# A change to a kernel

A Trainium2 kernel in raw Bass. Each change is traced through the code before it is run; then its result is given, and at the end why.

## The inputs

From the reference program:

~~~python
D_MODEL = 1024
BATCH = 1
SEQ = 256
DEPTH = 2
N_HEADS = 8
N_KV_HEADS = 2
HEAD_DIM = 64
ATTN_WIDTH = N_HEADS * HEAD_DIM
KV_WIDTH = N_KV_HEADS * HEAD_DIM
WINDOW = 128
BLOCK = 128
ROPE_DIM = HEAD_DIM // 4
ROPE_THETA = 500000.0
CONV_WIDTH = D_MODEL - ATTN_WIDTH
CONV_K = 3
MIX_WIDTH = ATTN_WIDTH + CONV_WIDTH
IN_WIDTH = ATTN_WIDTH + 2 * KV_WIDTH + 3 * CONV_WIDTH
SPLITS = (ATTN_WIDTH, ATTN_WIDTH + KV_WIDTH, ATTN_WIDTH + 2 * KV_WIDTH,
          ATTN_WIDTH + 2 * KV_WIDTH + CONV_WIDTH, ATTN_WIDTH + 2 * KV_WIDTH + 2 * CONV_WIDTH)
N_EXPERT_GROUPS = 4
EXPERTS_PER_GROUP = 8
N_EXPERTS = N_EXPERT_GROUPS * EXPERTS_PER_GROUP
TOP_K = 2
D_EXPERT = 512
MOE_BLOCK = 256
EPS = 1e-6
NEG_INF = -1e30
HEAD_DIM_2 = 128
ATTN_WIDTH_2 = N_HEADS * HEAD_DIM_2
IDX_HEADS = 16
IDX_DIM = 64
TOPK_MAX = 256
Q_BLOCK = 128
D_RNN = 1408
RNN_BLOCKS = 16
RNN_BLOCK_DIM = D_RNN // RNN_BLOCKS
CONV_WIDTH_2 = 4
LRU_C = 8.0
ROPE_THETA_2 = 10000.0
NORM_EPS = 1e-6
def setup_inputs(seed=0):
    out = dict(first_inputs(seed))
    for name, value in second_inputs(seed + 1).items():
        if name != "x":
            out[name + "_2"] = value
    return out
def setup_inputs(seed=0):
    import zlib
    import numpy as np
    out = dict(_drawn_inputs(seed))
    spreads = {}
    factors = {'attn_sink': 8.0,
     'norm_conv_out': 3.192,
     'b_router_group': 6.436,
     'b_router_expert': 4.127,
     'norm_g_2': 2.76,
     'conv_b_2': 3.291,
     'b_rg_2': 8.0,
     'b_ig_2': 8.0,
     'final_g_2': 2.78}
    for name, (base, spread) in spreads.items():
        noise = np.random.default_rng([zlib.crc32(name.encode()), seed]).standard_normal(out[name].shape)
        drawn = base * np.exp(spread * noise) if base else spread * noise
        out[name] = __import__('jax').numpy.asarray(drawn.astype(out[name].dtype))
    for name, factor in factors.items():
        out[name] = (out[name] * factor).astype(out[name].dtype)
    return out
~~~

## The kernel

This version passes the check below. Parts that the changes do not touch are left out, as marked.

~~~python
from contextlib import ExitStack
import numpy as np
import concourse.bass as bass
from concourse import mybir
F32 = mybir.dt.float32
I32 = mybir.dt.int32
ALU = mybir.AluOpType
ACT = mybir.ActivationFunctionType
AX = mybir.AxisListType
P = 128
SEQ = 256
NT = SEQ // P
D = 1024
KD = D // P
DEPTH = 2
# ... lines 16 to 36 left out
IH = 16
ID = 64
TOPK = min(256, SEQ // 4)
RNN = 1408
RT = RNN // P
# ... lines 42 to 44 left out
TAPS2 = 4
Q2, K2, V2, GA2, IQ2 = 0, 1024, 2048, 3072, 4096
IK2 = IQ2 + IH * ID
XR2 = IK2 + ID + IH
GR2 = XR2 + RNN
# ... lines 50 to 52 left out
BETWEEN = 2 * DEPTH
SECOND = BETWEEN + 1
FINAL = SECOND + DEPTH
RING = 6
# ... lines 57 to 63 stand in the diff
NBP = len(BLOCK_PAIRS)
COLS = {}
_at = 0
for _name, _n in [("g_attn", 4), ("g_conv", 4), ("conv1", 12), ("conv2", TAPS2 * RT), ("conv2_b", RT),
                  ("b_rg", RT), ("b_ig", RT), ("lam", RT)]:
# ... lines 69 to 76 left out
               [("out1", 0)], [("out1", 1)]]
OUT1 = [(0, 0, 1), (0, 1, 1), (0, 0, 0), (0, 1, 0), (1, 0, 1), (1, 0, 0), (1, 1, 1), (1, 1, 0)]
# ... lines 79 to 86 stand in the diff
        for h in range(HEADS):
            names += [("S1", layer, h + 1)] if h + 1 < HEADS else []
            names += [("PT1", layer, h)]
            names += [(g, layer, j) for g, j in BESIDE_HEAD[h]]
# ... lines 91 to 105 stand in the diff
        names += [("gr", layer, j) for j in range(6)]
        names += [("S2", layer, 0), ("ga", layer, 0)]
# ... lines 108 to 116 left out
TILE = psum_tiles()
assert len(TILE) == max(TILE.values()) + 1
# ... lines 119 to 132 left out
    def settle(self):
        if self.last is not None:
            self.eng.wait_ge(*self.last)
def program(nc, x_in, cols_in, rows_in, rope1_in, gains_in, router_in, w_in, w_out, w_gate, w_up, w_down,
            positions, w_in2, w_lru, w_oa, w_or, w_o, out, upto=99):
    with ExitStack() as ctx:
        def sem(name):
            return ctx.enter_context(nc.semaphore(name))
# ... lines 141 to 143 left out
        hT = ctx.enter_context(nc.sbuf_tensor("hT", [P, KD, SEQ], F32))
        ident = ctx.enter_context(nc.sbuf_tensor("ident", [P, P], F32))
        ones = ctx.enter_context(nc.sbuf_tensor("ones", [P, P], F32))
        zeros = ctx.enter_context(nc.sbuf_tensor("zeros", [P, P], F32))
        before = ctx.enter_context(nc.sbuf_tensor("before", [P, P], F32))
# ... lines 149 to 212 left out
        xr = carve("b2", RT, SEQ + TAPS2 - 1)
        xc = carve("b2", RT, SEQ)
# ... lines 215 to 238 left out
        psum_full = [sem(f"psum_full_{b}") for b in range(BANKS)]
        psum_read = [sem(f"psum_read_{b}") for b in range(BANKS)]
        x_loaded = [sem(f"x_loaded_{t}") for t in range(NT)]
# ... lines 242 to 247 left out
        own_dve = sem("dve_steps")
# ... lines 249 to 253 left out
        h_ready = sem("h_ready")
# ... lines 255 to 272 left out
        moe = [{n: sem(f"moe{l}_{n}") for n in ["picked", "wpicked", "full4", "full5", "full6", "full7", "read4", "read5",
                                                "read6", "read7", "silu", "scattered", "dve", "act", "x_ready"]}
               for l in range(DEPTH)]
        roped2 = sem("roped2")
        conv2_done = sem("conv2_done")
# ... lines 278 to 288 left out
        sig_ready = sem("sig_ready")
# ... lines 290 to 295 stand in the diff
            eng.wait_ge(psum_full[TILE[name] % BANKS], uses(name))
        def emptied(eng, name):
            eng.wait_ge(psum_read[TILE[name] % BANKS], uses(name))
        def col(layer, name, k, rows_=slice(0, P)):
            a, n = COLS[name]
            return cols[rows_, layer, a + k:a + k + 1]
        SINK0 = DEPTH * ROUTER_W
        INV0 = SINK0 + DEPTH * HEADS
# ... lines 304 to 306 left out
            return 32 if j == RING else 16
# ... lines 308 to 316 stand in the diff
                     + [("in", GA2, 512), ("in", GA2 + 512, 512)]
                     + [("in", MB2, 512), ("or", 0, 256), ("or", 256, 256)]
                     + [("in", MB2 + 512, 512), ("or", 512, 256), ("or", 768, 256)]
# ... lines 320 to 330 stand in the diff
        T_COMB, T_GU, T_NEXT, T_HID, T_OUT, PAIR_TILES = 0, 1, 3, 5, 6, 8
        MOE_TILES = 4 * PAIR_TILES
        PER_BANK = MOE_TILES // MOE_BANKS
# ... lines 334 to 343 left out
        def _(sp):
            for t in range(NT):
                sp.dma_start(x[:, t], x_in[t * P:(t + 1) * P]).then_inc(x_loaded[t], 16)
            for dst, src in ((rows[:], rows_in), (cols[:], cols_in), (pos_i[:], positions)):
                sp.dma_start(dst, src).then_inc(consts_loaded, 16)
            def left_by_experts(layer, slot):
                m = piece_last(TURN - MOE_RING + slot)
                sp.wait_ge(moe[layer][f"full{4 + m % 4}"], last_turn * PER_BANK + (m // 4 + 1))
            def mixer(layer):
                for j, (kind, c0, n) in enumerate(MIX_PIECES):
                    slot = mixer_piece(j)
                    if j == RING:
                        full(sp, ("q", layer, 1))
# ... lines 357 to 360 left out
            def expert_piece(layer, e0, n):
# ... lines 362 to 369 left out
                sp.dma_start(dst, src[e]).then_inc(w_loaded[f"moe{layer}"][slot], 16)
            def experts(layer):
                for n in range(TURN):
                    if n < RING:
                        nm, last_tile = MIX_LAST[n + 1]
                        full(sp, (nm, layer, last_tile))
                    elif n < MOE_RING:
                        emptied(sp, ("out1", layer, 7))
                    else:
                        m = piece_last(n - MOE_RING)
                        sp.wait_ge(moe[layer][f"full{4 + m % 4}"], m // 4 + 1)
                    expert_piece(layer, 0, n)
                sp.wait_ge(trips_ready, layer + 1)
                last = sp.value_load(trips_i[0:1, 1:2], min_val=GROUPS - 1, max_val=GROUPS * ROUNDS - 1)
                with sp.Fori(0, last) as i:
                    g = ((i + 1) % GROUPS) * PER_GROUP
                    for n in range(TURN):
                        m = piece_last((n - MOE_RING) % TURN)
                        sp.wait_ge(moe[layer][f"full{4 + m % 4}"],
                                   i * PER_BANK + (m // 4 + 1 + (PER_BANK if n >= MOE_RING else 0)))
                        expert_piece(layer, g, n)
                return last
# ... lines 392 to 414 left out
            for t in range(NT):
                sp.wait_ge(h_ready, NT * FINAL + t + 1)
# ... lines 417 to 419 left out
        def _(pool):
# ... lines 421 to 444 left out
            def inverse_rms(stage):
                for t in range(NT):
                    pool.wait_ge(mean_ready, NT * stage + t + 1)
                    inverse_root(stat[:, 2 + t:3 + t], stat[:, 4 + t:5 + t], 1)
            for layer in range(DEPTH):
                inverse_rms(2 * layer)
                pool.wait_ge(consts_loaded, 48)
                for f in range(4):
                    emptied(pool, ("u", layer, f))
                    S.settle()
                    S(pool.tensor_scalar(yc[:, f], cu[:, f, 0:SEQ], col(layer, "conv1", f), None, ALU.mult))
                    for tap in (1, 2):
                        S.settle()
                        S(pool.tensor_scalar(yc_t, cu[:, f, tap:tap + SEQ], col(layer, "conv1", 4 * tap + f), None,
# ... lines 459 to 462 left out
                for f in range(4):
                    emptied(pool, ("gb", layer, f))
                    S(pool.tensor_tensor(yc[:, f], yc[:, f], gb[:, f], ALU.mult), conv_out)
                emptied(pool, ("ss", layer, 0))
                inverse_root(stat[:, 8:12], stat[:, 12:16], 4)
                inverse_rms(2 * layer + 1)
                if layer + 1 < DEPTH:
                    full(pool, ("rank", layer, 0))
                    pool.dma_start(w_router[:, :, 0:ROUTER_W],
                                   router_in[layer + 1].rearrange("(k p) n -> p k n", p=P)).then_inc(router_loaded, 16)
            for stage in range(BETWEEN, FINAL + 1):
                inverse_rms(stage)
        @block.scalar
        def _(act):
            S = Steps(act, own_act)
            def load_gain(stage):
                if stage > 0:
                    act.wait_ge(h_ready, 2 * stage)
# ... lines 481 to 490 stand in the diff
                act.activation(dst, src, func, **kw).then_inc(psum_read[TILE[name] % BANKS], 1)
# ... lines 492 to 500 stand in the diff
                act.activation(lam_t[:, 1], lam_t[:, 0], ACT.Exp, scale=-1.0).then_inc(lam_exp, 1)
                act.wait_ge(angles_ready, 1)
# ... lines 503 to 513 stand in the diff
                for t in range(NT):
                    empty(("q", layer, t), qkv[:, t, 0:QW], bank(("q", layer, t))[:])
                for t in range(NT):
                    empty(("kv", layer, t), qkv[:, t, QW:], bank(("kv", layer, t))[:, 0:2 * KVW])
                def gate_tile(nm, j):
                    if nm in ("gc", "gb"):
                        empty((nm, layer, j), (gc if nm == "gc" else gb)[:, j], bank((nm, layer, j))[:, 0:SEQ])
                gate_tile("gc", 0)
                gate_tile("gc", 1)
                for j in range(2):
                    empty(("qkT", layer, j), qT1[:, 2 * j:2 * j + 2].rearrange("p a b -> p (a b)"),
                          bank(("qkT", layer, j))[:])
                empty(("qkT", layer, 2), kT1.rearrange("p a b -> p (a b)"), bank(("qkT", layer, 2))[:])
# ... lines 527 to 534 left out
                def convolved(f):
                    act.wait_ge(conv_out, 4 * layer + f + 1)
                    S(act.activation(sq[:, 4 + f], yc[:, f], ACT.Square))
                    S(act.activation(yT[:, 4 + f], yc[:, f], ACT.Copy, scale=col(layer, "g_conv", f)), conv_sq)
                exponentials(0)
                for hh in range(HEADS):
                    if hh == 6:
                        convolved(3)
                    empty(("PT1", layer, hh), pT1[:, hh % 2].rearrange("p a b -> p (a b)"),
# ... lines 544 to 551 left out
                    if hh % 2 == 1:
                        j = hh // 2
                        full(act, ("Y1", layer, j))
                        S(act.activation(sq[:, j], bank(("Y1", layer, j))[:, 0:SEQ], ACT.Square))
                        empty(("Y1", layer, j), yT[:, j], bank(("Y1", layer, j))[:, 0:SEQ], ACT.Copy,
                              scale=col(layer, "g_attn", j))
# ... lines 558 to 564 stand in the diff
                act.wait_ge(route_exp_in, 2 * layer + 2)
                act.activation(stat[:, 40:42], stat[:, 38:40], ACT.Exp).then_inc(route_exp_out, 1)
                if layer == DEPTH - 1:
                    full(act, ("rank", layer, 0))
                    act.dma_start(gain_second, gains_in[SECOND]).then_inc(gain_second_loaded, 16)
                empty(("gather", layer, 0), gathered(0, 0), bank(("gather", layer, 0))[:])
                act.wait_ge(trips_ready, layer + 1)
                n = act.value_load(trips_i[0:1, 0:1], min_val=GROUPS, max_val=GROUPS * ROUNDS)
                M = moe[layer]
                with act.Fori(0, n) as i:
                    def m_full(m):
                        act.wait_ge(M[f"full{4 + m % 4}"], i * PER_BANK + (m // 4 + 1))
                    def m_bank(m):
                        return banks[4 + m % 4]
                    for p in range(4):
# ... lines 580 to 588 left out
                        act.copy(gathered(1 - b, 0), m_bank(m)[:]).then_inc(M[f"read{4 + m % 4}"], 1)
                        m = m0 + T_HID
                        m_full(m)
                        act.copy(hidT[:, b], m_bank(m)[:]).then_inc(M[f"read{4 + m % 4}"], 1)
                        m = m0 + T_OUT
                        m_full(m)
                        act.copy(ysb[:, b, 0:512], m_bank(m)[:]).then_inc(M[f"read{4 + m % 4}"], 1)
            for t in range(NT):
                act.wait_ge(moe[DEPTH - 1]["x_ready"], t + 1)
                square(BETWEEN, t)
            for layer in range(DEPTH):
                stage = SECOND + layer
                for t in range(NT):
                    if layer == 0:
                        act.wait_ge(h_ready, NT * BETWEEN + t + 1)
# ... lines 604 to 615 stand in the diff
                        dst = (qT, kT, iqT)[c // 4]
                        pc, t = (c % 4) // 2, c % 2
                        empty(name, dst[:, 4 * pc:4 * pc + 4, t * P:(t + 1) * P],
                              bank(name)[:].rearrange("p (a b) -> p a b", a=4))
# ... lines 620 to 625 stand in the diff
                for j in range(12):
                    full(act, ("dots", layer, j))
                    if layer * 12 + j >= 2:
                        act.wait_ge(relu_done, layer * 12 + j - 1)
                    empty(("dots", layer, j), relu[:, j % 2], bank(("dots", layer, j))[:], ACT.Relu)
                act.wait_ge(roped2, 14 * (layer + 1))
                for j in range(RT):
                    full(act, ("gates", layer, j))
                    S(act.activation(ra[:, j], bank(("gates", layer, j))[:, 0:SEQ], ACT.Sigmoid,
                                     bias=col(layer, "b_rg", j)))
                    empty(("gates", layer, j), ui[:, j], bank(("gates", layer, j))[:, SEQ:2 * SEQ], ACT.Sigmoid,
                          bias=col(layer, "b_ig", j))
                S.settle()
                act.wait_ge(decay_ready, 1)
                act.wait_ge(conv2_done, layer + 1)
                for j in range(RT):
                    S(act.activation(tanh_a[:, j], ra[:, j], ACT.Tanh, scale=decay[:, layer, j:j + 1]),
                      tanh_ready if j == RT - 1 else None)
# ... lines 644 to 646 left out
                for j in range(6):
                    w = min(2, RT - 2 * j)
                    name = ("gr", layer, j)
                    full(act, name)
                    if j >= 2:
                        emptied(act, ("gr", layer, j - 2))
# ... lines 653 to 664 left out
                for hh in range(HEADS):
                    empty(("PT2", layer, hh), pT2[:, hh % 2], bank(("PT2", layer, hh))[:, 0:3 * P])
# ... lines 667 to 669 left out
                emptied(act, ("ga", layer, HEADS - 1))
# ... lines 671 to 673 left out
                for nm in ("mb", "ma"):
                    for j in range(8):
                        full(act, (nm, layer, j))
                        if (nm, j) not in (("mb", 0), ("mb", 1)):
                            emptied(act, (nm, layer, j - 2) if j >= 2 else ("mb", layer, 6 + j))
                        S(act.activation(s2.rearrange("p a b -> p (a b)")[:, (j % 2) * SEQ:(j % 2 + 1) * SEQ],
                                         bank((nm, layer, j))[:, 0:SEQ], ACT.Sigmoid), sig_ready)
            for t in range(NT):
                emptied(act, ("out2", DEPTH - 1, 2 + t))
                square(FINAL, t)
        @block.vector
        def _(dve):
            S = Steps(dve, own_dve)
            def normalise(stage, t, dst=h):
                k = NT * stage + t + 1
# ... lines 689 to 691 left out
                dve.wait_ge(rstd_ready, k + min((stage + 1) // 2, DEPTH))
                if stage == SECOND:
                    dve.wait_ge(gain_second_loaded, 16)
                else:
                    dve.wait_ge(gain_loaded, 16 * (stage + (stage < SECOND)))
# ... lines 697 to 708 stand in the diff
            dve.wait_ge(masks_ready, 1)
            def second_block_tables():
                dve.wait_ge(consts_loaded, 48)
                lam = cols[:, :, COLS["lam"][0]:COLS["lam"][0] + RT]
# ... lines 713 to 752 left out
                                           op0=ALU.max, op1=ALU.add))
                S.settle()
# ... lines 755 to 761 stand in the diff
                    emptied(dve, ("q", layer, t))
                    emptied(dve, ("kv", layer, t))
# ... lines 764 to 784 left out
                def gated_input(j):
                    name = ("u", layer, j)
                    emptied(dve, ("gc", layer, j))
                    full(dve, name)
                    S.settle()
                    S.marks(dve.tensor_tensor(cu[:, j, 1:SEQ + 1], bank(name)[:, 0:SEQ], gc[:, j], ALU.mult),
                            psum_read[TILE[name] % BANKS], uses(name))
                sink = rows[:, SINK0 + layer * HEADS:SINK0 + (layer + 1) * HEADS]
                def logits(hh):
# ... lines 794 to 852 left out
            def router(layer):
# ... lines 854 to 930 left out
            def experts(layer):
# ... lines 932 to 952 left out
                dve.tensor_copy(gathered(0, 1), bank(name)[:]).then_inc(psum_read[TILE[name] % BANKS], 1)
                n = dve.value_load(trips_i[0:1, 0:1], min_val=GROUPS, max_val=GROUPS * ROUNDS)
                STEPS = 3
                with dve.Fori(0, n) as i:
# ... lines 957 to 959 left out
                    def m_full(m):
                        dve.wait_ge(M[f"full{4 + m % 4}"], i * PER_BANK + (m // 4 + 1))
# ... lines 962 to 987 left out
                for t in range(NT):
                    for hf in range(2):
                        xs = x[:, t, hf * 512:(hf + 1) * 512]
                        S(dve.tensor_tensor(xs, banks[2 * t + hf][:], xs, ALU.add), M["x_ready"] if hf else None)
                for t in range(NT):
                    normalise(2 * layer + 2, t, h if layer + 1 < DEPTH else x)
            def second(layer):
                stage = SECOND + layer
                if layer == 0:
# ... lines 997 to 1015 stand in the diff
                    full(dve, name)
                    if c >= 4:
                        full(dve, ("ropeT", layer, c - 4))
# ... lines 1019 to 1032 left out
                    S.marks(dve.tensor_tensor(dst[:, :, 0], dst[:, :, 0], tmp[:, :, 0], ALU.subtract),
                            psum_read[TILE[name] % BANKS], uses(name))
                    S(dve.tensor_tensor(dst[:, :, 1], dst[:, :, 1], tmp[:, :, 1], ALU.add), roped2 if c < 12 else None)
# ... lines 1036 to 1041 stand in the diff
                        if j < 4:
                            hd = 8 * (j // 2) + 2 * piece_ + j % 2
# ... lines 1044 to 1073 left out
                emptied(dve, ("gates", layer, RT - 1))
# ... lines 1075 to 1099 left out
                def logits(hh):
# ... lines 1101 to 1122 left out
                def attended(hh):
                    name = ("Y2", layer, hh)
                    full(dve, name)
                    S.marks(dve.tensor_copy(qT[:, hh], bank(name)[:, 0:SEQ]), psum_read[TILE[name] % BANKS], uses(name))
                logits(0)
                weights(0)
                for hh in range(HEADS):
                    if hh + 1 < HEADS:
                        logits(hh + 1)
# ... lines 1132 to 1139 left out
                for j in range(8):
                    name = ("mb", layer, j)
                    dve.wait_ge(sig_ready, layer * 16 + j + 1)
                    S.marks(dve.tensor_tensor(merged[:, j], sig[j % 2], bank(name)[:, SEQ:], ALU.mult),
                            psum_read[TILE[name] % BANKS], uses(name))
                for j in range(8):
# ... lines 1146 to 1148 left out
                    S.marks(dve.tensor_tensor(pT2[:, 0, 0:SEQ], sig[j % 2], bank(name)[:, SEQ:], ALU.mult),
                            psum_read[TILE[name] % BANKS], uses(name))
                    S.settle()
                    S(dve.tensor_tensor(merged[:, j], merged[:, j], pT2[:, 0, 0:SEQ], ALU.add), merged_ready)
                for i in range(4):
                    name = ("out2", layer, i)
                    pc, t = i // 2, i % 2
                    full(dve, name)
                    xs = x[:, t, pc * 512:(pc + 1) * 512]
                    S.marks(dve.tensor_tensor(xs, bank(name)[:], xs, ALU.add), psum_read[TILE[name] % BANKS], uses(name))
# ... lines 1159 to 1173 stand in the diff
                second(layer)
        @block.tensor
        def _(pe):
            def claim(name):
                if TILE[name] >= BANKS:
                    pe.wait_ge(psum_read[TILE[name] % BANKS], uses(name) - 1)
            def done(mm, name):
                mm.then_inc(psum_full[TILE[name] % BANKS], 1)
            def keep_clock(name, n):
# ... lines 1183 to 1205 stand in the diff
                for k in range(KD):
                    mm = pe.matmul(bank(name)[:, 0:n], hT[:, k, t * P:(t + 1) * P], w[:, k, 0:n],
                                   start=(k == 0), stop=(k == KD - 1))
                done(mm, name)
            def by_feature(dst, w, f, rhs=None, nk=KD):
                rhs = hT if rhs is None else rhs
# ... lines 1212 to 1214 left out
            def gather(dst, half, pair):
# ... lines 1216 to 1223 left out
            for layer in range(DEPTH):
                seg = f"mix{layer}"
# ... lines 1226 to 1234 stand in the diff
                    by_token(("kv", layer, t), w, 2 * KVW, t)
                def gate_tile(nm, j):
                    w_ = arrive({"gc": 2, "u": 3, "gb": 4}[nm])
                    name = (nm, layer, j)
                    claim(name)
                    done(by_feature(bank(name)[:, 0:SEQ], w_, j), name)
# ... lines 1241 to 1243 left out
                for j in range(3):
                    name = ("qkT", layer, j)
                    claim(name)
                    for k in range(2):
                        for t in range(NT):
                            src = (qkv[:, t, (2 * j + k) * P:(2 * j + k + 1) * P] if j < 2 else
                                   (qkv[:, t, QW:QW + KVW] if k == 0 else kswap[:, t]))
                            mm = pe.transpose(bank(name)[:, k * SEQ + t * P:k * SEQ + (t + 1) * P], src, ident[:])
                    done(mm, name)
                for j in range(3):
                    emptied(pe, ("qkT", layer, j))
                def scores(hh):
                    name = ("S1", layer, hh)
                    claim(name)
# ... lines 1258 to 1262 left out
                    done(mm, name)
# ... lines 1264 to 1274 left out
                for hh in range(HEADS):
# ... lines 1276 to 1280 left out
                    for kb in range(NT):
                        for qb in range(NT):
                            mm = pe.transpose(bank(name)[:, kb * SEQ + qb * P:kb * SEQ + (qb + 1) * P],
                                              s1[:, hh % 2, qb, kb * P:(kb + 1) * P], ident[:])
                    done(mm, name)
# ... lines 1286 to 1291 left out
                    emptied(pe, ("PT1", layer, hh))
                    yn = ("Y1", layer, hh // 2)
                    if hh % 2 == 0:
                        claim(yn)
# ... lines 1296 to 1300 left out
                    if hh % 2 == 1:
                        done(mm, yn)
                for j in range(4):
                    emptied(pe, ("Y1", layer, j))
                name = ("ss", layer, 0)
                claim(name)
# ... lines 1307 to 1311 left out
                                           start=(j == 0), stop=(j == 3))
# ... lines 1313 to 1323 stand in the diff
                done(mm, name)
                name = ("rank", layer, 0)
                keep_clock(name, IDLE_ROUTER)
# ... lines 1327 to 1333 left out
                done(mm, name)
                keep_clock(("gather", layer, 0), IDLE_PICKS)
                pe.wait_ge(moe[layer]["picked"], 1)
                for half in range(2):
                    name = ("gather", layer, half)
                    claim(name)
                    done(gather(bank(name), half, 0), name)
                M = moe[layer]
                seg = f"moe{layer}"
                last_static = TILE[("gather", layer, 1)]
                for b in range(BANKS):
                    n_b = last_static // BANKS + (1 if b <= last_static % BANKS else 0)
                    pe.wait_ge(psum_read[b], n_b)
# ... lines 1347 to 1350 left out
                with pe.Fori(0, n) as i:
                    def m_claim(m):
                        if m >= MOE_BANKS:
# ... lines 1354 to 1358 left out
                    def m_done(mm, m):
                        mm.then_inc(M[f"full{4 + m % 4}"], 1)
# ... lines 1361 to 1374 left out
                    for p in range(4):
# ... lines 1376 to 1403 left out
                        for half in range(2):
                            m = m0 + T_NEXT + half
                            m_claim(m)
                            m_done(gather(m_bank(m), half, (p + 1) % 4), m)
# ... lines 1408 to 1411 left out
                        for f in range(FE):
                            mm = pe.transpose(m_bank(m)[:, f * P:(f + 1) * P], hid[:, b, f * P:(f + 1) * P], ident[:])
# ... lines 1414 to 1431 left out
            for layer in range(DEPTH):
                def arrive2(j):
                    at = layer * NB2 + j
                    kind, _, n = B2_PIECES[j]
                    pe.wait_ge(w_loaded["b2"][at % RING], 16 * (at // RING + 1))
# ... lines 1437 to 1445 stand in the diff
                            w_ = arrive2(p0 + j // 2)
                        name = (nm, layer, j)
                        claim(name)
# ... lines 1449 to 1455 stand in the diff
                    pe.wait_ge(roped2, 14 * layer + c + 1)
                    for k in range(4 if c < 12 else 1):
# ... lines 1458 to 1463 stand in the diff
                            w = arrive2(PROPE + c // 2)
                        by_token(name, w, 512 if c < 12 else P, c % 2)
# ... lines 1466 to 1471 stand in the diff
                        w = arrive2(PV + j // 2)
                    by_token(name, w, 512, j % 2)
                for c in range(8, 14):
                    emptied(pe, ("ropeT", layer, c))
                for j in range(0, 12, 2):
                    names = [("dots", layer, j), ("dots", layer, j + 1)]
                    for n_ in names:
                        claim(n_)
                    cnt, w_ = (4, P) if j < 4 else (2, SEQ)
                    for k in range(cnt):
                        for odd in range(2):
# ... lines 1483 to 1489 left out
                            if k == cnt - 1:
                                done(mm, names[odd])
                wr, wi = arrive2(PLRU), arrive2(PLRU + 1)
                pe.wait_ge(conv2_done, layer + 1)
                for j in range(RT):
                    name = ("gates", layer, j)
                    claim(name)
                    mine = [(n, i) for n, (jj, i) in enumerate(BLOCK_PAIRS) if jj == j]
                    for g, wg_ in enumerate((wr, wi)):
                        for n, i in mine:
                            mm = pe.matmul(bank(name)[:, g * SEQ:(g + 1) * SEQ], wg_[:, n], xc[:, i],
                                           start=(n == mine[0][0]), stop=(n == mine[-1][0]))
                    done(mm, name)
                rnn_inputs("gr", PGR)
# ... lines 1504 to 1575 left out
def kernel(**inputs):
# ... lines 1577 to 1597 left out
    router = np.concatenate([a["w_router_group"], a["w_router_expert"]], axis=2)
# ... lines 1599 to 1613 left out
~~~

## The check

Each version is built for the chip and then run in the instruction-level simulator with its race detector on. The run must end, and the outputs must be finite and agree with the reference within bounds. A version can fail by a data race, a semaphore race, a deadlock, NaN or inf, wrong values, a read of memory that it has not written, or a refusal by the build. The simulator fills memory that was never written with NaN and refuses most reads of bytes that still belong to an earlier tile.

## Change 1, to the kernel above

~~~diff
--- before.py
+++ after.py
@@ -57,7 +57,7 @@
 EXTRA = 2
 SLOT_F = 4096
 BANKS = 8
-IDLE_START, IDLE_EXPERTS, IDLE_MIXER, IDLE_BETWEEN, IDLE_ROUTER, IDLE_PICKS = 16, 18, 12, 26, 22, 9
+IDLE_START, IDLE_EXPERTS, IDLE_MIXER, IDLE_BETWEEN, IDLE_ROUTER, IDLE_PICKS = 16, 16, 6, 36, 22, 9
 MOE_BANKS = 4
 BLOCK_PAIRS = [(j, i) for j in range(RT) for i in range(RT)
                if i * P < -(-(j + 1) * P // RBD) * RBD and (i + 1) * P > (j * P // RBD) * RBD]
@@ -79,8 +79,9 @@
 def psum_tiles():
     names = []
     for layer in range(DEPTH):
-        names += [("hT", 2 * layer, j) for j in range(4)]
-        names += [("q", layer, t) for t in range(NT)] + [("kv", layer, t) for t in range(NT)]
+        for t in range(NT):
+            names += [("hT", 2 * layer, 2 * t), ("hT", 2 * layer, 2 * t + 1), ("q", layer, t)]
+        names += [("kv", layer, t) for t in range(NT)]
         names += [("gc", layer, j) for j in range(2)]
         names += [("qkT", layer, j) for j in range(3)]
         names += [("S1", layer, 0), ("u", layer, 0)]
@@ -91,15 +92,16 @@
             names += [("Y1", layer, h // 2)] if h % 2 == 0 else []
         names += [("ss", layer, 0)]
         names += [("out1", layer, i) for i in range(2, 8)]
-        names += [("hT", 2 * layer + 1, j) for j in range(4)]
-        names += [("logits", layer, 0), ("rank", layer, 0), ("gather", layer, 0), ("gather", layer, 1)]
+        names += [("hT", 2 * layer + 1, 0), ("hT", 2 * layer + 1, 1), ("logits", layer, 0)]
+        names += [("hT", 2 * layer + 1, 2), ("hT", 2 * layer + 1, 3), ("rank", layer, 0), ("gather", layer, 0), ("gather", layer, 1)]
     for layer in range(DEPTH):
-        names += [("hT", SECOND + layer, j) for j in range(4)]
-        names += [("xr", layer, j) for j in range(6)]
+        names += [("hT", SECOND + layer, 0), ("hT", SECOND + layer, 1)]
         for c in range(15):
             names += [("rope", layer, c)] if c < 14 else []
+            names += [("hT", SECOND + layer, 2), ("hT", SECOND + layer, 3)] if c == 0 else []
             names += [("ropeT", layer, c - 2)] if c >= 2 else []
         names += [("ropeT", layer, 13)]
+        names += [("xr", layer, j) for j in range(6)]
         names += [("v", layer, j) for j in range(4)]
         names += [("dots", layer, j) for j in range(12)]
         names += [("gates", layer, j) for j in range(RT)]
@@ -290,6 +292,8 @@
         merged_ready = sem("merged_ready")
         def bank(name):
             return banks[TILE[name] % BANKS]
+        def hT_part(j):
+            return hT[:, 4 * (j % 2):4 * (j % 2) + 4, j // 2 * P:(j // 2 + 1) * P]
         def uses(name):
             return TILE[name] // BANKS + 1
         def full(eng, name):
@@ -308,9 +312,9 @@
         MIX_PIECES = [("in", 0, QW), ("in", QW, 2 * KVW), ("in", QW + 2 * KVW + CW, CW),
                       ("in", QW + 2 * KVW + 2 * CW, CW), ("in", QW + 2 * KVW, CW), ("out", 0, 512), ("out", 512, 512)]
         MIX_LAST = [("q", 1), ("kv", 1), ("gc", 3), ("u", 3), ("gb", 3), ("out1", 3), ("out1", 7)]
-        B2_PIECES = ([("in", XR2, 512), ("in", XR2 + 512, 512), ("in", XR2 + 1024, 384)]
-                     + [("in", Q2, 512), ("in", Q2 + 512, 512), ("in", K2, 512), ("in", K2 + 512, 512)]
+        B2_PIECES = ([("in", Q2, 512), ("in", Q2 + 512, 512), ("in", K2, 512), ("in", K2 + 512, 512)]
                      + [("in", IQ2, 512), ("in", IQ2 + 512, 512), ("in", IK2, 128)]
+                     + [("in", XR2, 512), ("in", XR2 + 512, 512), ("in", XR2 + 1024, 384)]
                      + [("in", V2, 512), ("in", V2 + 512, 512)]
                      + [("lru", 0, NBP * P), ("lru", 1, NBP * P)]
                      + [("in", GR2, 512), ("in", GR2 + 512, 512), ("in", GR2 + 1024, 384)]
@@ -320,11 +324,11 @@
                      + [("in", MA2, 512), ("oa", 0, 512), ("in", MA2 + 512, 512), ("oa", 512, 512)]
                      + [("o", 0, 512), ("o", 512, 512)])
         NB2 = len(B2_PIECES)
-        B2_LAST = ([("xr", 1), ("xr", 3), ("xr", 5)] + [("rope", c) for c in (1, 3, 5, 7, 9, 11, 13)]
+        B2_LAST = ([("rope", c) for c in (1, 3, 5, 7, 9, 11, 13)] + [("xr", 1), ("xr", 3), ("xr", 5)]
                    + [("v", 1), ("v", 3)] + [("gates", RT - 1)] * 2 + [("gr", 1), ("gr", 3), ("gr", 5), ("ga", 3), ("ga", 7)]
                    + [("mb", 3), ("mb", 1), ("mb", 3), ("mb", 7), ("mb", 5), ("mb", 7),
                       ("ma", 3), ("ma", 3), ("ma", 7), ("ma", 7), ("out2", 1), ("out2", 3)])
-        PXR, PROPE, PV, PLRU, PGR, PGA, PMB, PMA, PO = 0, 3, 10, 12, 14, 17, 19, 25, 29
+        PROPE, PXR, PV, PLRU, PGR, PGA, PMB, PMA, PO = 0, 7, 10, 12, 14, 17, 19, 25, 29
         def piece(slot, k, n):
             words = ring[:, slot, 0:k * n] if slot < RING else extra[:, slot - RING, 0:k * n]
             return words.rearrange("p (k n) -> p k n", k=k)
@@ -481,10 +485,10 @@
                 act.dma_start(gain[:], gains_in[stage]).then_inc(gain_loaded, 16)
             def square(stage, t):
                 S(act.activation(h[:, t], x[:, t], ACT.Square, accum_out=stat[:, t:t + 1]), sumsq_ready)
-            def even_hT(stage):
-                for j in (0, 2):
+            def copy_hT(stage, *tiles):
+                for j in tiles:
                     full(act, ("hT", stage, j))
-                    act.copy(hT[:, 2 * j:2 * j + 2].rearrange("p a b -> p (a b)"), bank(("hT", stage, j))[:]
+                    act.copy(hT_part(j), bank(("hT", stage, j))[:].rearrange("p (a b) -> p a b", b=P)
                              ).then_inc(psum_read[TILE[("hT", stage, j)] % BANKS], 1)
             def empty(name, dst, src, func=ACT.Copy, **kw):
                 full(act, name)
@@ -492,9 +496,6 @@
             load_gain(0)
             act.dma_start(cos1, rope1_in[:, 0]).then_inc(rope1_loaded, 16)
             act.dma_start(sin1, rope1_in[:, 1]).then_inc(rope1_loaded, 16)
-            for t in range(NT):
-                act.wait_ge(x_loaded[t], 16)
-                square(0, t)
             def second_block_tables():
                 act.wait_ge(consts_loaded, 48)
                 act.wait_ge(lam_in, 1)
@@ -503,11 +504,13 @@
                 S(act.activation(sin2[:], sin2[:], ACT.Sin))
                 S(act.activation(cos2[:], cos2[:], ACT.Sin), tables2_ready)
             for layer in range(DEPTH):
-                if layer > 0:
-                    for t in range(NT):
+                for t in range(NT):
+                    if layer > 0:
                         act.wait_ge(moe[layer - 1]["x_ready"], t + 1)
-                        square(2 * layer, t)
-                even_hT(2 * layer)
+                    else:
+                        act.wait_ge(x_loaded[t], 16)
+                    square(2 * layer, t)
+                    copy_hT(2 * layer, *((0, 1) if t == 0 else (2,)))
                 load_gain(2 * layer + 1)
                 if layer == 0:
                     second_block_tables()
@@ -558,7 +561,7 @@
                 for t in range(NT):
                     emptied(act, ("out1", layer, 5 + 2 * t))
                     square(2 * layer + 1, t)
-                even_hT(2 * layer + 1)
+                copy_hT(2 * layer + 1, 0, 1, 2)
                 load_gain(2 * layer + 2)
                 act.wait_ge(route_exp_in, 2 * layer + 1)
                 act.activation(small[:, 3, :, 0:GROUPS], small[:, 2, :, 0:GROUPS], ACT.Exp).then_inc(route_exp_out, 1)
@@ -604,12 +607,8 @@
                     else:
                         emptied(act, ("out2", layer - 1, 2 + t))
                     square(stage, t)
-                even_hT(stage)
+                    copy_hT(stage, *((0, 1) if t == 0 else (2,)))
                 load_gain(stage + 1)
-                for j in range(6):
-                    w = min(2, RT - 2 * j)
-                    empty(("xr", layer, j), xr[:, 2 * j:2 * j + w, TAPS2 - 1:],
-                          bank(("xr", layer, j))[:, 0:w * SEQ].rearrange("p (a b) -> p a b", a=w))
                 for c in range(14):
                     name = ("ropeT", layer, c)
                     if c < 12:
@@ -620,6 +619,10 @@
                     else:
                         t = c - 12
                         empty(name, ikT[:, t * P:(t + 1) * P], bank(name)[:, 0:P])
+                for j in range(6):
+                    w = min(2, RT - 2 * j)
+                    empty(("xr", layer, j), xr[:, 2 * j:2 * j + w, TAPS2 - 1:],
+                          bank(("xr", layer, j))[:, 0:w * SEQ].rearrange("p (a b) -> p a b", a=w))
                 for j in range(4):
                     pc, t = j // 2, j % 2
                     empty(("v", layer, j), vv[:, t, pc * 512:(pc + 1) * 512], bank(("v", layer, j))[:])
@@ -697,12 +700,11 @@
                 S(dve.scalar_tensor_tensor(out=dst[:, t], in0=x[:, t], scalar=stat[:, 4 + t:5 + t],
                                            in1=gain_second if stage == SECOND else gain[:],
                                            op0=ALU.mult, op1=ALU.mult), h_ready)
-            def odd_hT(stage):
-                for j in (1, 3):
-                    name = ("hT", stage, j)
-                    full(dve, name)
-                    dve.tensor_copy(hT[:, 2 * j:2 * j + 2].rearrange("p a b -> p (a b)"), bank(name)[:]
-                                    ).then_inc(psum_read[TILE[name] % BANKS], 1)
+            def last_hT(stage):
+                name = ("hT", stage, 3)
+                full(dve, name)
+                dve.tensor_copy(hT_part(3), bank(name)[:].rearrange("p (a b) -> p a b", b=P)
+                                ).then_inc(psum_read[TILE[name] % BANKS], 1)
             for t in range(NT):
                 dve.wait_ge(x_loaded[t], 16)
                 normalise(0, t)
@@ -755,7 +757,7 @@
                 S(dve.tensor_scalar(decay[:], lam_t[:, 3], LRU_C / 2, None, ALU.mult), decay_ready)
             def first_mixer(layer):
                 stage = 2 * layer
-                odd_hT(stage)
+                last_hT(stage)
                 if layer == 0:
                     second_block_tables()
                 for t in range(NT):
@@ -997,19 +999,7 @@
                     dve.wait_ge(tables2_ready, 1)
                     S.settle()
                 S(dve.memset(xr[:, :, 0:TAPS2 - 1], 0.0))
-                odd_hT(stage)
-                for j in range(RT):
-                    emptied(dve, ("xr", layer, j // 2))
-                    if j == 0:
-                        S.settle()
-                    S(dve.tensor_scalar(xc[:, j], xr[:, j, 0:SEQ], col(layer, "conv2", j), col(layer, "conv2_b", j),
-                                        ALU.mult, ALU.add))
-                    for tap in range(1, TAPS2):
-                        S.settle()
-                        S(dve.scalar_tensor_tensor(out=xc[:, j], in0=xr[:, j, tap:tap + SEQ],
-                                                   scalar=col(layer, "conv2", tap * RT + j), in1=xc[:, j],
-                                                   op0=ALU.mult, op1=ALU.add),
-                          conv2_done if (j, tap) == (RT - 1, TAPS2 - 1) else None)
+                last_hT(stage)
                 for c in range(14):
                     name = ("rope", layer, c)
                     t = c % 2
@@ -1036,6 +1026,18 @@
                     if c >= 12:
                         S.settle()
                         S(dve.tensor_copy(roped[:, c % 4, ID:2 * ID], roped[:, c % 4, 0:ID]), roped2)
+                for j in range(RT):
+                    emptied(dve, ("xr", layer, j // 2))
+                    if j == 0:
+                        S.settle()
+                    S(dve.tensor_scalar(xc[:, j], xr[:, j, 0:SEQ], col(layer, "conv2", j), col(layer, "conv2_b", j),
+                                        ALU.mult, ALU.add))
+                    for tap in range(1, TAPS2):
+                        S.settle()
+                        S(dve.scalar_tensor_tensor(out=xc[:, j], in0=xr[:, j, tap:tap + SEQ],
+                                                   scalar=col(layer, "conv2", tap * RT + j), in1=xc[:, j],
+                                                   op0=ALU.mult, op1=ALU.add),
+                          conv2_done if (j, tap) == (RT - 1, TAPS2 - 1) else None)
                 for j in range(12):
                     emptied(dve, ("dots", layer, j))
                     for piece_ in range(4 if j < 4 else 2):
@@ -1159,15 +1161,15 @@
                     if pc == 1:
                         S.settle()
                         normalise(stage + 1, t)
-            for layer in range(DEPTH):
-                first_mixer(layer)
-                odd_hT(2 * layer + 1)
-                router(layer)
-                experts(layer)
             S(dve.tensor_scalar(causal[:, 0:P], before[:], NEG, None, ALU.mult))
             S(dve.memset(causal[:, P:2 * P], 0.0))
             S(dve.tensor_scalar(causal[:, 2 * P:], before[:], NEG, None, ALU.mult))
             S.settle()
+            for layer in range(DEPTH):
+                first_mixer(layer)
+                last_hT(2 * layer + 1)
+                router(layer)
+                experts(layer)
             for t in range(NT):
                 normalise(SECOND, t)
             for layer in range(DEPTH):
@@ -1183,23 +1185,20 @@
                 claim(name)
                 for _ in range(n):
                     pe.matmul(bank(name)[:, 0:P], zeros[:], ones[:], start=True, stop=True)
-            def turn_h(stage, idle):
-                after_experts = stage > 0 and stage % 2 == 0
-                keep_clock(next(("hT", stage, j) for j in range(4)
-                                if not after_experts or TILE[("hT", stage, j)] % BANKS >= MOE_BANKS), idle)
-                for t in range(NT):
-                    pe.wait_ge(h_ready, NT * stage + t + 1)
-                    for j in range(4):
-                        name = ("hT", stage, j)
-                        if t == 0:
-                            claim(name)
-                        for k in range(2):
-                            f = 2 * j + k
-                            mm = pe.transpose(bank(name)[:, k * SEQ + t * P:k * SEQ + (t + 1) * P],
-                                              h[:, t, f * P:(f + 1) * P], ident[:])
-                        if t == NT - 1:
-                            done(mm, name)
-                for j in range(4):
+            def turn_h(stage, t, idle=0):
+                if idle > 0:
+                    after_experts = stage == SECOND or (stage > 0 and stage % 2 == 0)
+                    keep_clock(next(("hT", stage, j) for j in range(2 * t, 4)
+                                    if not after_experts or TILE[("hT", stage, j)] % BANKS >= MOE_BANKS), idle)
+                pe.wait_ge(h_ready, NT * stage + t + 1)
+                for j in (2 * t, 2 * t + 1):
+                    name = ("hT", stage, j)
+                    claim(name)
+                    for k in range(4):
+                        f = 4 * (j % 2) + k
+                        mm = pe.transpose(bank(name)[:, k * P:(k + 1) * P], h[:, t, f * P:(f + 1) * P], ident[:])
+                    done(mm, name)
+                for j in (2 * t, 2 * t + 1):
                     emptied(pe, ("hT", stage, j))
             def by_token(name, w, n, t):
                 claim(name)
@@ -1226,9 +1225,9 @@
                 def arrive(j):
                     pe.wait_ge(w_loaded[seg][mixer_piece(j)], mixer_count(j))
                     return piece(mixer_piece(j), KD, MIX_PIECES[j][2])
-                turn_h(2 * layer, IDLE_START if layer == 0 else IDLE_EXPERTS)
-                w = arrive(0)
-                for t in range(NT):
+                for t in range(NT):
+                    turn_h(2 * layer, t, (IDLE_START if layer == 0 else IDLE_EXPERTS) if t == 0 else 0)
+                    w = arrive(0)
                     by_token(("q", layer, t), w, 512, t)
                 w = arrive(1)
                 for t in range(NT):
@@ -1313,11 +1312,12 @@
                 done(mm, name)
                 for i in range(2, 8):
                     mixer_out(i)
-                turn_h(2 * layer + 1, IDLE_MIXER)
                 pe.wait_ge(router_loaded, 16 * (layer + 1))
                 name = ("logits", layer, 0)
-                claim(name)
-                for t in range(NT):
+                for t in range(NT):
+                    turn_h(2 * layer + 1, t, 0 if t == 0 else IDLE_MIXER)
+                    if t == 0:
+                        claim(name)
                     for k in range(KD):
                         mm = pe.matmul(bank(name)[:, t * P:(t + 1) * P], hT[:, k, t * P:(t + 1) * P], w_router[:, k],
                                        start=(k == 0), stop=(k == KD - 1))
@@ -1437,9 +1437,6 @@
                     if kind == "lru":
                         return ring[:, at % RING, 0:n].rearrange("p (b n) -> p b n", n=P)
                     return piece(at % RING, RT if kind == "or" else KD, n)
-                if layer == 0:
-                    pe.wait_ge(moe[DEPTH - 1]["x_ready"], NT)
-                turn_h(SECOND + layer, IDLE_BETWEEN if layer == 0 else IDLE_MIXER)
                 def rnn_inputs(nm, p0):
                     for j in range(6):
                         if j % 2 == 0:
@@ -1449,7 +1446,6 @@
                         for f in range(min(2, RT - 2 * j)):
                             mm = by_feature(bank(name)[:, f * SEQ:(f + 1) * SEQ], w_, 2 * (j % 2) + f)
                         done(mm, name)
-                rnn_inputs("xr", PXR)
                 def turn_rope(c):
                     name = ("ropeT", layer, c)
                     claim(name)
@@ -1458,6 +1454,8 @@
                         mm = pe.transpose(bank(name)[:, k * P:(k + 1) * P], roped[:, c % 4, k * P:(k + 1) * P], ident[:])
                     done(mm, name)
                 for c in range(15):
+                    if c < NT:
+                        turn_h(SECOND + layer, c, IDLE_BETWEEN if layer == 0 and c == 0 else 0)
                     if c < 14:
                         name = ("rope", layer, c)
                         if c % 2 == 0:
@@ -1466,6 +1464,7 @@
                     if c >= 2:
                         turn_rope(c - 2)
                 turn_rope(13)
+                rnn_inputs("xr", PXR)
                 for j in range(4):
                     name = ("v", layer, j)
                     if j % 2 == 0:
~~~

### Trace

1. The diff, in order.
 - The `IDLE_*` counts change.
 - `psum_tiles` reorders: the `hT` tiles pair per token half around `q`, `logits` and `rope`, and `xr` follows `ropeT`.
 - `hT_part` is a new view of `hT`.
 - `B2_PIECES`, `B2_LAST`, `PROPE` and `PXR` put rope before xr.
 - ACT: `copy_hT` replaces `even_hT`. Squares interleave with copies, and the xr copies follow the ropeT copies.
 - DVE: `last_hT` replaces `odd_hT`, the conv follows the rope loop, and the `causal` writes move ahead of the first layer.
 - PE: `turn_h` works per t, the `moe[DEPTH - 1]["x_ready"]` wait is removed, `router_loaded` is waited for earlier, and `rnn_inputs("xr")` moves later.

2. Layout. `turn_h` puts feature `f = 4 * (j % 2) + k` of token tile t = j//2 in columns k*128..k*128+127 of tile j. `hT_part(j)` is `hT[:, 4*(j%2):+4, (j//2)*P:+P]`, shape [128,4,128]. The source is a 512-column bank viewed as (4,128). For j=3 that is features 4..7, tokens 128..255. The bytes match, fp32 to fp32, within one bank, and ACT and DVE may both read PSUM.

3. Partial reads of `hT`. `by_token(("q", layer, 0))` reads tokens 0..127, whose tiles 0 and 1 were awaited by `emptied(pe, ("hT", stage, j))`. q1 and kv come after tiles 2 and 3. `rope` c=0 uses t=0 and runs after `turn_h(.,0)`; c=1 runs after `turn_h(.,1)`. `by_feature` (gc, xr) needs all tokens and comes later. Logits t follows `turn_h` t. Every first read is covered.

4. Tile numbers. `BESIDE_HEAD` is partly unseen; taking it as the remaining gc, u and gb tiles plus out1 0 and 1 (11 tiles) gives 60 tiles per first-block layer. Layer 0: hT0=0, hT1=1, q0=2, hT2=3, hT3=4, q1=5, kv=6,7. Router part: out1 2..7 = 46..51, hT 52,53, logits 54 (bank 6), hT2 55 (bank 7), hT3 56, rank 57 (bank 1), gather 58,59. PE issues the claims in that order. Logits stays open across hT2 and hT3, but in another bank. Its t=1 `start` clears only bits; columns 0..127 are complete and keep their data. `gather` 1 is still last, so `last_static` holds.

5. Second block: hT 120,121 (banks 0,1), rope0 122, hT2 123 (bank 3), hT3 124 (bank 4), rope1 125, rope2 126, ropeT0 127, rope3 128. PE: c=0 gives hT0, hT1, rope0; c=1 gives hT2, hT3, rope1; c=2 gives rope2, ropeT0; and at the end ropeT12, ropeT13, xr, v. The list has the same order. rope3 claims bank 0 behind hT0, and rope4 (130) claims bank 2 behind rope0; both are drained by then.

6. The removed wait. Is a write to banks 0..3 now free to meet the DVE add `banks[2 * t + hf][:]`? With idle 36, `keep_clock` takes the first j whose bank is at least `MOE_BANKS`: under this count j=3, bank 4, so `next` finds one. The transposes into bank 0 come after `pe.wait_ge(h_ready, 11)`. `h_ready` 11 comes from `normalise(SECOND, 0)`, issued after the adds and both BETWEEN normalisations; ACT's BETWEEN squares waited for `x_ready` 1 and 2 and feed `sumsq_ready`. The adds are therefore finished.

7. Is bank 4 still being read from the expert loop at that `keep_clock`? The waits that could close this would lie in 1414 to 1431, left out. Before the change, stage 2 (tile 60, also bank 4) ran its idle matmuls after the same loop code without an `x_ready` wait, under the race detector. That is evidence from the same bank, not a printed closure.

8. Other idle calls. Stage 2 takes hT0, bank 4. Stage 1 at t=1 takes hT2 (55, bank 7) and claims behind tile 47. Stage 2 at t=1 reaches banks 0..3 (hT3=64, q1=65) only after `h_ready` 5 or more, which follows all adds. Nothing is open there.

9. Deadlock at stage 0? ACT: square 0, then `copy_hT(0, 0, 1)`, needing PE, which needs `h_ready` 1, from DVE via Pool. Pool waits per t (`NT * stage + t + 1`). The first lines of `normalise` are left out; its printed rstd wait uses k. Then square 1, `h_ready` 2, PE `turn_h(0,1)`, ACT copies tile 2, and DVE `last_hT` copies tile 3. ACT's tables wait for `lam_in` follows DVE's `last_hT`, which needs only PE. No cycle.

10. The same at SECOND+1 (stage 6): DVE adds out2 2, waits for square(6,0), and releases `h_ready` 13. It adds out2 3, then `normalise(6,1)` waits for square(6,1), which sits behind ACT's copies of hT0 and hT1. PE has issued all out2 tiles and needs only 13 for those. The chain advances. `load_gain(7)` waits for 14, signalled by `normalise(6,1)`.

11. Stage 2*layer+1: ACT squares both t, then copies 0, 1, 2; DVE passes both normalisations before tile 3. PE turns t=0, runs half the logits, then turns t=1. The `router_loaded` value for layer 1 comes from Pool after rank of layer 0, so it depends on nothing later. The first load's issuer is left out.

12. WAR on `h` and `hT`. `square` writes `h[:, 1]` while PE may transpose `h[:, 0]`: disjoint. A copy into `hT` waits for `full` of a tile whose transposes follow all older matmuls on PE, and the Trainium skill's TensorE page says matmuls start and complete in program order.

13. Weight ring: pieces 0..6 are rope, 7..9 xr, 10 v. `B2_LAST` lists rope 1,3,..,13, then xr 1,3,5, index for index. `arrive2(PROPE + c // 2)` gives 0..6, with width 128 at 6, and `PXR` = 7 gives widths 512, 512, 384. The total and all later indices are unchanged. The SP loader is left out, but each list agrees with the others.

14. DVE, ACT and PE orders: rope, conv, dots on DVE; ropeT, xr, v, dots on ACT; rope/ropeT, xr, v, dots, gates on PE. DVE's conv waits for ACT's xr, which waits for PE. The dots relu on ACT waits for `relu_done` from DVE after conv. PE waits for `conv2_done` after issuing dots. No loop.

15. Is xr or its pad overwritten by rope temporaries or by qT? The pad is set by `S(dve.memset(xr[:, :, 0:TAPS2 - 1], 0.0))`, now long before conv. xr and xc are separate `carve` calls; the layouts of tmp, roped and qT are left out. xc outlived rope in the old order, so it is not under the rope scratch; for xr nothing printed decides it.

16. `causal` now precedes the experts. Its source `before` is covered by `dve.wait_ge(masks_ready, 1)`, and a settle follows. Its allocation is left out; sharing with first-block buffers would spoil it, and no printed line shows sharing.

17. Weighing: every printed order, count and layout agrees. The riskiest new access is the bank 0 transpose without the `x_ready` wait, closed by `pe.wait_ge(h_ready, NT * stage + t + 1)`. The residual risk is the unseen placement of `causal` and `xr`. The forecast is that the version should pass.

Verdict before the run: it passes the check (chance of passing: 82 in 100).

### Result

The version passed the check.

## Why change 1 passed

A near version failed with a data race:

~~~text
PsumBankConflict: PSUM bank conflict (core 0): DVE READ(bank0) and the earlier PE WRITE(bank0) both use PSUM bank 0, partitions 0-31, and nothing orders them: the earlier instruction is PE instruction #3134 and engine DVE is only synchronized with PE instructions through #3124.
Prior Instruction I-5787 :  PE Matmult out=[dt.float32@bank0_set:[[512, 128], [1, 128]]] in=[dt.float32@ones_set:[[128, 128], [1, 128]], dt.float32@zeros_set:[[128, 128], [1, 128]]] start_tensor_calc=True stop_tensor_calc=True tile_size=(128, 128) tile_position=(0, 0) 
[cut]
~~~

From that version to this one:

~~~diff
--- before.py
+++ after.py
@@ -1187,6 +1187,8 @@
                     pe.matmul(bank(name)[:, 0:P], zeros[:], ones[:], start=True, stop=True)
             def turn_h(stage, t, idle=0):
-                keep_clock(next(("hT", stage, j) for j in range(2 * t, 4)
-                                if stage % 2 or TILE[("hT", stage, j)] % BANKS >= MOE_BANKS or idle == 0), idle)
+                if idle > 0:
+                    after_experts = stage == SECOND or (stage > 0 and stage % 2 == 0)
+                    keep_clock(next(("hT", stage, j) for j in range(2 * t, 4)
+                                    if not after_experts or TILE[("hT", stage, j)] % BANKS >= MOE_BANKS), idle)
                 pe.wait_ge(h_ready, NT * stage + t + 1)
                 for j in (2 * t, 2 * t + 1):
~~~

The idle matmuls of `keep_clock` were the easiest place to break. Hunk 21 removes `pe.wait_ge(moe[DEPTH - 1]["x_ready"], NT)`, which held PE until DVE had added `banks[2 * t + hf][:]`, banks 0 to 3. The idle burst now runs before `pe.wait_ge(h_ready, NT * stage + t + 1)`, so only the choice of tile protects those banks.

`after_experts = stage == SECOND or (...)` makes that choice. SECOND is 5, an odd stage. Its tiles hT0, hT1, hT2 and hT3 are 120, 121, 123 and 124, in banks 0, 1, 3 and 4, so the filter takes hT3. That bank is available because `rope` 0 now sits between the pairs. The real transposes into bank 0 wait for `h_ready` 11, which DVE signals after the adds.

The near version tested `stage % 2`, true for 5, and took hT0 in bank 0. Its message names a PE matmult of `zeros` and `ones` into bank 0 against a DVE read. That is the idle burst; the read is likely the experts' final add, since the DVE instruction is cut.

The rule comes from the message and the Trainium skill's PSUM page: two engines on one bank and quadrant must be ordered.

On a chip. No chip run of this version is shown, and a pass in the simulator leaves that open.

The trace in hindsight. The forecast was right. Step 6 decided it: the idle burst lands in bank 4 and the bank 0 transposes wait for `h_ready` 11. The near version's message supports it. Step 4 took the content of `BESIDE_HEAD` as 11 tiles, a guess from left-out lines; the message's bank 0 agrees with tile 120. Steps 7, 13, 15 and 16 touched left-out lines (end of the expert loop, SP loader, layout of `xr`, allocation of `causal`). The pass settles these doubts for the simulator only: bank 4 was free at the burst, and neither `xr` nor `causal` was spoiled.

To carry over. When a wait before clock-keeping matmuls is removed, work out which PSUM bank the burst writes at every stage, including one whose number does not fit the parity test, and who still reads that bank.
